# Re-grouping the layer-1 attention and routing into three block groups, with the working-buffer counts and the held-weight places rearranged to match

A Trainium2 kernel in Tile, reviewed for correctness before it was run.

## The reference

~~~python
import math
import jax, jax.numpy as jnp
from jax import lax
import numpy as np
D_MODEL = 1024
BATCH = 1
SEQ = 1024
DEPTH = 2
N_A = max(1, DEPTH // 2)
N_B = DEPTH - N_A
HGRN_HEADS = 8
HGRN_DK = D_MODEL // HGRN_HEADS
HGRN_DV = D_MODEL // HGRN_HEADS
HGRN_FDIM = HGRN_HEADS * HGRN_DK
HGRN_CHUNK = 16
SB_HEADS = 8
SB_HEAD_DIM = 128
SB_DIM = SB_HEADS * SB_HEAD_DIM
SB_QBLOCK = 128
PEER_HEADS = 4
PEER_NKEYS = 128
PEER_N = PEER_NKEYS * PEER_NKEYS
PEER_DK = 256
PEER_TOPK = 16
PEER_TOKEN_BLOCK = 128
NORM_EPS = 1e-6
kernel_name = 'hgrn2_stickbreak_peer_yoco'
def rms_norm(x, g):
    xf = x.astype(jnp.float32)
    y = xf * lax.rsqrt(jnp.mean(xf * xf, axis=-1, keepdims=True) + NORM_EPS)
    return (y * g.astype(jnp.float32)).astype(x.dtype)
def modulate(xn, shift, scale):
    return xn * (1 + scale[:, None, :]) + shift[:, None, :]
def hgrn2_mixer(xn, w_in, lb, onorm_g, w_out):
    b, s, _ = xn.shape
    nc = s // HGRN_CHUNK
    proj = xn @ w_in
    q, f, i, g = jnp.split(proj, [HGRN_FDIM, 2 * HGRN_FDIM, 2 * HGRN_FDIM + D_MODEL], axis=-1)
    lbf = lb.astype(jnp.float32)
    fgate = lbf + (1 - lbf) * jax.nn.sigmoid(f.astype(jnp.float32))
    log_f = jnp.log(fgate)
    k = 1 - fgate
    q = jax.nn.silu(q.astype(jnp.float32))
    v = i.astype(jnp.float32)
    def to_chunks(t, d):
        return t.reshape(b, nc, HGRN_CHUNK, HGRN_HEADS, d).transpose(1, 0, 3, 2, 4)
    causal = jnp.tril(jnp.ones((HGRN_CHUNK, HGRN_CHUNK), dtype=bool))
    def step(state, inp):
        qc, kc, vc, lfc = inp
        cum = jnp.cumsum(lfc, axis=2)
        last = cum[:, :, -1:, :]
        qd = qc * jnp.exp(cum)
        kd = kc * jnp.exp(-cum)
        scores = jnp.where(causal, jnp.einsum('bhtk,bhsk->bhts', qd, kd), 0.0)
        o = (jnp.einsum('bhts,bhsv->bhtv', scores, vc)
             + jnp.einsum('bhtk,bhkv->bhtv', qd, state))
        new_state = (jnp.exp(last[:, :, 0, :])[..., None] * state
                     + jnp.einsum('bhsk,bhsv->bhkv', kc * jnp.exp(last - cum), vc))
        return new_state, o
    state0 = jnp.zeros((b, HGRN_HEADS, HGRN_DK, HGRN_DV), jnp.float32)
    _, o = lax.scan(step, state0, (to_chunks(q, HGRN_DK), to_chunks(k, HGRN_DK),
                                   to_chunks(v, HGRN_DV), to_chunks(log_f, HGRN_DK)))
    o = o.transpose(1, 0, 3, 2, 4).reshape(b, s, HGRN_HEADS, HGRN_DV)
    o = o * lax.rsqrt(jnp.mean(o * o, axis=-1, keepdims=True) + NORM_EPS)
    o = o.reshape(b, s, D_MODEL) * onorm_g.astype(jnp.float32) * jax.nn.silu(g.astype(jnp.float32))
    return o.astype(xn.dtype) @ w_out
def shared_kv(h, c_act, kv_ada_w, kv_ada_b, kv_norm_g, kv_w):
    b, s, _ = h.shape
    shift, scale = jnp.split(c_act @ kv_ada_w + kv_ada_b, 2, axis=-1)
    hn = modulate(rms_norm(h, kv_norm_g), shift, scale)
    kv = (hn @ kv_w).reshape(b, s, 2, SB_HEADS, SB_HEAD_DIM)
    k = kv[:, :, 0].transpose(0, 2, 1, 3)
    v = kv[:, :, 1].transpose(0, 2, 1, 3)
    return k, v
def stick_breaking_mixer(xn, k_sh, v_sh, w_q, w_out):
    b, s, _ = xn.shape
    nq = s // SB_QBLOCK
    q = (xn @ w_q).reshape(b, s, SB_HEADS, SB_HEAD_DIM).transpose(0, 2, 1, 3) * (1.0 / math.sqrt(SB_HEAD_DIM))
    loc = jnp.arange(SB_QBLOCK)
    tri = (loc[:, None] >= loc[None, :]).astype(jnp.float32)
    outs = []
    for i in range(nq):
        nk = i + 1
        qi = q[:, :, i * SB_QBLOCK:(i + 1) * SB_QBLOCK]
        kb = k_sh[:, :, :nk * SB_QBLOCK].reshape(b, SB_HEADS, nk, SB_QBLOCK, SB_HEAD_DIM)
        vb = v_sh[:, :, :nk * SB_QBLOCK].reshape(b, SB_HEADS, nk, SB_QBLOCK, SB_HEAD_DIM)
        z = jnp.einsum('bhqd,bhnsd->bhqns', qi, kb).astype(jnp.float32)
        s_pos = jnp.arange(nk * SB_QBLOCK).reshape(nk, SB_QBLOCK)
        t_pos = i * SB_QBLOCK + loc
        mask = s_pos[None, :, :] < t_pos[:, None, None]
        log_keep = jnp.where(mask, jax.nn.log_sigmoid(-z), 0.0)
        cs_in = jnp.einsum('bhqnj,js->bhqns', log_keep, tri)
        blk = cs_in[..., 0]
        after = lax.cumsum(blk, axis=3, reverse=True) - blk
        a = jnp.where(mask, jnp.exp(z + cs_in + after[..., None]), 0.0)
        outs.append(jnp.einsum('bhqns,bhnsd->bhqd', a.astype(vb.dtype), vb))
    o = jnp.concatenate(outs, axis=2)
    o = o.transpose(0, 2, 1, 3).reshape(b, s, SB_DIM)
    return o @ w_out
def peer_ffn(xn, w_q, subkeys, u, v):
    b, s, d = xn.shape
    t = b * s
    nb = t // PEER_TOKEN_BLOCK
    xt = xn.reshape(t, d)
    qr = (xt @ w_q).reshape(t, PEER_HEADS, 2, PEER_DK // 2)
    sc = jnp.einsum('thpd,hpnd->thpn', qr, subkeys).astype(jnp.float32)
    s1, i1 = lax.top_k(sc[:, :, 0], PEER_TOPK)
    s2, i2 = lax.top_k(sc[:, :, 1], PEER_TOPK)
    cand = (s1[..., :, None] + s2[..., None, :]).reshape(t, PEER_HEADS, PEER_TOPK * PEER_TOPK)
    best, flat = lax.top_k(cand, PEER_TOPK)
    e1 = jnp.take_along_axis(i1, flat // PEER_TOPK, axis=-1)
    e2 = jnp.take_along_axis(i2, flat % PEER_TOPK, axis=-1)
    experts = (e1 * PEER_NKEYS + e2).reshape(nb, PEER_TOKEN_BLOCK, PEER_HEADS * PEER_TOPK)
    gates = jax.nn.softmax(best, axis=-1).reshape(nb, PEER_TOKEN_BLOCK, PEER_HEADS * PEER_TOPK)
    def block(args):
        xc, ec, gc = args
        hid = jnp.einsum('cd,ced->ce', xc, jnp.take(u, ec, axis=0)).astype(jnp.float32)
        w = (gc * jax.nn.gelu(hid, approximate=False)).astype(xc.dtype)
        return jnp.einsum('ce,ced->cd', w, jnp.take(v, ec, axis=0))
    out = lax.map(block, (xt.reshape(nb, PEER_TOKEN_BLOCK, d), experts, gates))
    return out.reshape(b, s, d)
def setup_inputs(seed: int = 0) -> dict:
    key = jax.random.key(seed)
    ks = jax.random.split(key, 22)
    D = D_MODEL
    def nrm(k, shape, std):
        return jax.random.normal(k, shape, jnp.float32) * std
    return {
        'x': nrm(ks[0], (BATCH, SEQ, D), 1.0),
        'c': nrm(ks[1], (BATCH, D), 1.0),
        'ada_w': nrm(ks[2], (DEPTH, D, 6 * D), 0.5 * D ** -0.5),
        'ada_b': nrm(ks[3], (DEPTH, 6 * D), 0.02),
        'norm_mix_g': 1.0 + nrm(ks[4], (DEPTH, D), 0.02),
        'norm_ffn_g': 1.0 + nrm(ks[5], (DEPTH, D), 0.02),
        'hgrn_w_in': nrm(ks[6], (N_A, D, 2 * HGRN_FDIM + 2 * D), D ** -0.5),
        'hgrn_lb_logits': nrm(ks[7], (N_A + 1, HGRN_FDIM), 0.5),
        'hgrn_onorm_g': 1.0 + nrm(ks[8], (N_A, D), 0.02),
        'hgrn_w_out': nrm(ks[9], (N_A, D, D), D ** -0.5),
        'kv_ada_w': nrm(ks[10], (D, 2 * D), 0.5 * D ** -0.5),
        'kv_ada_b': nrm(ks[11], (2 * D,), 0.02),
        'kv_norm_g': 1.0 + nrm(ks[12], (D,), 0.02),
        'kv_w': nrm(ks[13], (D, 2 * SB_DIM), D ** -0.5),
        'sb_w_q': nrm(ks[14], (N_B, D, SB_DIM), D ** -0.5),
        'sb_w_out': nrm(ks[15], (N_B, SB_DIM, D), SB_DIM ** -0.5),
        'peer_w_q': nrm(ks[16], (DEPTH, D, PEER_HEADS * PEER_DK), D ** -0.5),
        'peer_subkeys': nrm(ks[17], (DEPTH, PEER_HEADS, 2, PEER_NKEYS, PEER_DK // 2), (PEER_DK // 2) ** -0.5),
        'peer_u': nrm(ks[18], (DEPTH, PEER_N, D), D ** -0.5),
        'peer_v': nrm(ks[19], (DEPTH, PEER_N, D), PEER_HEADS ** -0.5),
        'final_norm_g': 1.0 + nrm(ks[20], (D,), 0.02),
    }
def reference(x, c, ada_w, ada_b, norm_mix_g, norm_ffn_g, hgrn_w_in, hgrn_lb_logits,
              hgrn_onorm_g, hgrn_w_out, kv_ada_w, kv_ada_b, kv_norm_g, kv_w, sb_w_q,
              sb_w_out, peer_w_q, peer_subkeys, peer_u, peer_v, final_norm_g):
    c_act = jax.nn.silu(c)
    lb_all = jnp.cumsum(jax.nn.softmax(hgrn_lb_logits.astype(jnp.float32), axis=0), axis=0)
    h = x
    k_sh = None
    v_sh = None
    for l in range(DEPTH):
        mod = c_act @ ada_w[l] + ada_b[l]
        sh1, sc1, g1, sh2, sc2, g2 = jnp.split(mod, 6, axis=-1)
        hn = modulate(rms_norm(h, norm_mix_g[l]), sh1, sc1)
        if l < N_A:
            mix = hgrn2_mixer(hn, hgrn_w_in[l], lb_all[l], hgrn_onorm_g[l], hgrn_w_out[l])
        else:
            mix = stick_breaking_mixer(hn, k_sh, v_sh, sb_w_q[l - N_A], sb_w_out[l - N_A])
        h = h + g1[:, None, :] * mix
        hn = modulate(rms_norm(h, norm_ffn_g[l]), sh2, sc2)
        h = h + g2[:, None, :] * peer_ffn(hn, peer_w_q[l], peer_subkeys[l], peer_u[l], peer_v[l])
        if l == N_A - 1:
            k_sh, v_sh = shared_kv(h, c_act, kv_ada_w, kv_ada_b, kv_norm_g, kv_w)
    return rms_norm(h, final_norm_g)
_drawn_inputs = setup_inputs
def setup_inputs(seed=0):
    import zlib
    import numpy as np
    out = dict(_drawn_inputs(seed))
    spreads = {}
    factors = {'norm_mix_g': 6.387,
     'norm_ffn_g': 37.152,
     'hgrn_lb_logits': 3.934,
     'hgrn_onorm_g': 8.0,
     'kv_ada_b': 6.29,
     'kv_norm_g': 28.028,
     'final_norm_g': 8.099}
    for name, (base, spread) in spreads.items():
        noise = np.random.default_rng([zlib.crc32(name.encode()), seed]).standard_normal(out[name].shape)
        drawn = base * np.exp(spread * noise) if base else spread * noise
        out[name] = __import__('jax').numpy.asarray(drawn.astype(out[name].dtype))
    for name, factor in factors.items():
        out[name] = (out[name] * factor).astype(out[name].dtype)
    return out
~~~

## The kernel before

This version passed the check below.

~~~python
import math
from contextlib import ExitStack, nullcontext
import numpy as np
import concourse.bass as bass
import concourse.tile as tile
from concourse import mybir
from concourse.masks import make_identity
from concourse._compat import with_exitstack
F32 = mybir.dt.float32
BF16 = mybir.dt.bfloat16
I32 = mybir.dt.int32
U32 = mybir.dt.uint32
AF = mybir.ActivationFunctionType
ALU = mybir.AluOpType
PSUM = bass.MemoryType.PSUM
DRAM = bass.MemoryType.DRAM
EPS = 1e-6
G0 = [[0, 1], [2, 3, 4], [5, 6, 7]]
G1 = [[0, 1, 2, 3], [4, 5, 6, 7]]
GH, GMAX = 3, 4
TAIL = 2
PRE = 0
FREE = 1
LEAD, RLEAD = 100, 60
NC = 2
NEG = -3.0e38
T0, PERIOD = 305.0, 207.0
W0 = [(5, 230), (250, T0 + 2 * PERIOD - 25), (T0 + 1.8 * PERIOD, T0 + 5 * PERIOD - 60)]
W1 = [(T0 + 4.7 * PERIOD, T0 + 8.2 * PERIOD), (T0 + 7.9 * PERIOD, T0 + 11.8 * PERIOD)]
@with_exitstack
def tile_model(ctx, tc, x, cin, small, ada, w_in, w_out, kvada, kvw, sbq, sbo, wq, subk, tab0, tab1, out):
    nc = tc.nc
    V, S, G, T = nc.vector, nc.scalar, nc.gpsimd, nc.tensor
    cp = ctx.enter_context(tc.tile_pool(name="cp", bufs=1))
    sp = ctx.enter_context(tc.tile_pool(name="sp", bufs=1))
    bp = ctx.enter_context(tc.tile_pool(name="bp", bufs=1))
    pp = ctx.enter_context(tc.tile_pool(name="pp", bufs=1, space=PSUM))
    dp = ctx.enter_context(tc.tile_pool(name="dp", bufs=1, space=DRAM))
    BUFS = dict(wt=4, h=8, T=2, K=2, g=7, hn2=1, hq=2, gs=1, st=1)
    PBUFS = dict(ps=2, pj=2, po=1, pq=1, va=2)
    seq = [0]
    def unit(tag, shape=(128, 1024)):
        seq[0] += 1
        return bp.tile(list(shape), F32, tag=tag, name=f"{tag}_{seq[0]}", bufs=BUFS[tag])
    spare_half = []
    def half_tile():
        if not spare_half:
            t = unit("g", (128, 2048))
            spare_half.extend([t[:, 0:1024], t[:, 1024:2048]])
        return spare_half.pop(0)
    def ktile():
        return unit("K", (128, 4096))
    def group_tile(n=GMAX):
        t = unit("T", (128, 1024 * GMAX))
        spare = [t[:, 1024 * i:1024 * i + 1024] for i in range(n, GMAX)]
        return t[:, 0:1024 * n].rearrange("p (k t) -> p k t", k=8), spare
    def parts(t):
        return [t[:, 1024 * i:1024 * i + 1024] for i in range(4)]
    def at(t):
        tc.cur_priority = int(20 * t) + 10
    def sm(tag, shape, dt=F32, bufs=2):
        seq[0] += 1
        return sp.tile(list(shape), dt, tag=tag, name=f"{tag}_{seq[0]}", bufs=bufs)
    def bank(tag="ps"):
        seq[0] += 1
        return pp.tile([128, 512], F32, tag=tag, name=f"{tag}_{seq[0]}", bufs=PBUFS[tag])
    last = {}
    def after(key):
        return tc.issue_after(last[key]) if key in last else nullcontext()
    def load(dst, ap):
        last["load"] = nc.sync.dma_start(out=dst, in_=ap).ins
    def hold(ap, places):
        if not places:
            return wload(ap)
        t = places.pop(0)
        load(t, ap)
        return t.rearrange("p (k n) -> p k n", k=8)
    def wload(ap, tag="wt", shape=(128, 8, 128)):
        t = unit(tag, shape)
        load(t if len(shape) == 2 else t.rearrange("p k n -> p (k n)"), ap)
        return t
    crow, trow = unit("wt", (128, 1024))[0:1, :], unit("wt", (128, 1024))[0:1, :]
    nc.sync.dma_start(out=crow, in_=cin)
    sml = cp.tile([128, small.shape[1]], F32, name="sml")
    nc.sync.dma_start(out=sml, in_=small)
    adab = sml[:, 8:104]
    nmg, nfg = sml[:, 104:120], sml[:, 120:136]
    kvg, kvb = sml[:, 136:144], sml[:, 144:160]
    fin = sml[:, 184:192]
    ong, lbl = sml[:, 160:168], sml[:, 168:184]
    ident = cp.tile([128, 128], F32, name="ident")
    make_identity(nc, ident)
    anti = cp.tile([128, 128], F32, name="anti")
    G.memset(anti, 0.0)
    G.affine_select(out=anti, in_=anti, compare_op=ALU.not_equal, fill=1.0, base=-127, pattern=[[1, 128]], channel_multiplier=1)
    ones = cp.tile([128, 128], F32, name="ones")
    G.memset(ones, 1.0)
    nhalf = cp.tile([128, GH, 8], F32, name="nhalf")
    G.memset(nhalf, -0.5)
    iota16 = cp.tile([128, 16], F32, name="iota16")
    G.iota(iota16, pattern=[[1, 16]], base=0, channel_multiplier=0, allow_small_or_imprecise_dtypes=True)
    amask = cp.tile([128, 128], I32, name="amask")
    neg = cp.tile([128, 1], F32, name="neg")
    G.memset(neg, -1.0)
    start = cp.tile([128, GH * 8, 16], BF16, name="start")
    G.memset(start, 0.0)
    G.memset(start[:, :, 0:1], 1.0)
    delta = cp.tile([128, 32], F32, name="delta")
    G.memset(delta, 0.0)
    for i in range(4):
        G.affine_select(out=delta, in_=delta, compare_op=ALU.not_equal, fill=1.0, base=-32 * i, pattern=[[-1, 32]], channel_multiplier=1)
    def zero_where(t, pattern, base, cm, op):
        G.affine_select(out=t, in_=t, compare_op=op, fill=0.0, base=base, pattern=pattern, channel_multiplier=cm)
    mk = []
    for lvl in range(3):
        m = sm("qr", [128, 128 * GMAX], bufs=1)[:, 0:128]
        G.memset(m, 1.0)
        if lvl == 0:
            zero_where(m, [[1, 128]], 0, -1, ALU.is_ge)
            v3 = m.rearrange("p (c j) -> p c j", j=16)
            zero_where(v3, [[-16, 8], [0, 16]], 0, 1, ALU.is_ge)
        else:
            B = 16 << (lvl - 1)
            v3 = m.rearrange("p (c two j) -> p c two j", two=2, j=B)
            G.memset(v3[:, :, 0, :], 0.0)
            z = v3[:, :, 1, :]
            n = 128 // (2 * B)
            zero_where(z, [[-2 * B, n], [0, B]], 0, 1, ALU.is_ge)
            zero_where(z, [[2 * B, n], [0, B]], B - 1, -1, ALU.is_ge)
        mi = cp.tile([128, 128], I32, name=f"mk{lvl}")
        V.tensor_copy(mi, m)
        mk.append(mi)
    m = sm("qr", [128, 128 * GMAX], bufs=1)[:, 0:128]
    G.memset(m, 0.0)
    G.affine_select(out=m, in_=m, compare_op=ALU.is_gt, fill=1.0, base=-127, pattern=[[1, 128]], channel_multiplier=1)
    V.tensor_copy(amask, m)
    NSC = 2
    scTs = []
    for i in range(NSC):
        t = cp.tile([128, 128], F32, name=f"scT{i}")
        G.memset(t, 0.0)
        scTs.append(t)
    hts = [unit("h") for _ in range(8)]
    def row_bcast(col, k0, n, tag):
        ps = bank(tag)
        for k in range(n):
            T.transpose(ps[:, 128 * k:128 * k + 128], col[:, k0 + k:k0 + k + 1].to_broadcast([128, 128]), ident)
        return ps
    S.activation(trow, crow, AF.Tanh, scale=0.5)
    V.scalar_tensor_tensor(crow, trow, 1.0, crow, op0=ALU.add, op1=ALU.mult)
    act_c = unit("hn2")
    for half in range(2):
        c = slice(512 * half, 512 * half + 512)
        ps = bank()
        T.matmul(ps, lhsT=ones[0:1, :], rhs=crow[:, c], start=True, stop=True)
        S.activation(act_c[:, c], ps, AF.Copy, scale=0.5)
    lb = cp.tile([128, 8], F32, name="lb")
    fb = cp.tile([128, 8], F32, name="fb")
    fa = cp.tile([128, 8], F32, name="fa")
    onh = cp.tile([128, 8], F32, name="onh")
    V.tensor_sub(lb, lbl[:, 0:8], lbl[:, 8:16])
    S.activation(lb, lb, AF.Sigmoid)
    V.tensor_scalar(out=fb, in0=lb, scalar1=-0.5, scalar2=0.5, op0=ALU.mult, op1=ALU.add)
    V.tensor_scalar(out=fa, in0=lb, scalar1=0.5, scalar2=0.5, op0=ALU.mult, op1=ALU.add)
    V.tensor_scalar_mul(onh, ong, 0.5)
    modc = [cp.tile([128, 48], F32, name=f"modc{l}") for l in range(2)]
    modk = cp.tile([128, 16], F32, name="modk")
    def mod_cols(dst, src_ap, n, bias, tags):
        acc = sm("macc", [128, 16])
        for g in range(n):
            w = tags[g % len(tags)]
            w = half_tile() if isinstance(w, str) else w
            load(w, src_ap[g])
            V.scalar_tensor_tensor(w, w, 1.0, act_c, op0=ALU.mult, op1=ALU.mult, accum_out=acc[:, g:g + 1])
        V.tensor_add(dst[:, 0:n], acc[:, 0:n], bias)
    LATE = ["half"]
    def mod(l, m, tags):
        mod_cols(modc[l][:, 8 * m:8 * m + 8], ada[l, 8 * m:8 * m + 8], 8, adab[:, 48 * l + 8 * m:48 * l + 8 * m + 8], tags)
    def fold_gain(scale, gain):
        V.scalar_tensor_tensor(scale, scale, 1.0, gain, op0=ALU.add, op1=ALU.mult)
    def mods_mix(l, tags):
        mod(l, 0, tags[:8])
        mod(l, 1, tags[-8:])
        fold_gain(modc[l][:, 8:16], nmg[:, 8 * l:8 * l + 8])
    def mods_ffn(l):
        mod(l, 2, LATE)
        mod(l, 3, LATE)
        mod(l, 4, LATE)
        fold_gain(modc[l][:, 32:40], nfg[:, 8 * l:8 * l + 8])
    def mods_out(l):
        mod(l, 5, LATE)
    def rstd_of(src, scratch, tag):
        n = len(scratch)
        ss = sm(f"ss_{tag}", [128, 2])
        for i, t in enumerate(scratch):
            S.activation(t, src[:, 1024 // n * i:1024 // n * (i + 1)], AF.Square, accum_out=ss[:, i:i + 1])
        r = sm(f"rstd_{tag}", [128, 1])
        if n == 2:
            G.tensor_tensor(out=ss[:, 0:1], in0=ss[:, 0:1], in1=ss[:, 1:2], op=ALU.add)
        G.tensor_scalar(out=r, in0=ss[:, 0:1], scalar1=1.0 / 1024, scalar2=EPS, op0=ALU.mult, op1=ALU.add)
        G.tensor_tensor(out=r, in0=r, in1=nhalf[:, 0, 0:1], op=ALU.pow)
        return r
    def normed(h, dst):
        r = rstd_of(h, [dst], "mix")
        S.activation(dst, h, AF.Copy, scale=r)
        return dst
    def normed_blocks(blocks):
        return [normed(hts[b], t) for b, t in zip(blocks, parts(ktile()))]
    def norm_T(hs, dst, scale, shift, rev=False):
        for half in range(2):
            ps = bank()
            for j in range(4):
                k = 4 * half + j
                if rev:
                    T.matmul(ps[:, 128 * j:128 * j + 128], lhsT=hs[:, 128 * k:128 * k + 128], rhs=anti, start=True, stop=True)
                else:
                    T.transpose(ps[:, 128 * j:128 * j + 128], hs[:, 128 * k:128 * k + 128], ident)
            for j in range(4):
                k = 4 * half + j
                src = ps[:, 128 * j:128 * j + 128]
                if j % 2:
                    last["norm"] = S.activation(dst[:, k, :], src, AF.Identity, scale=scale[:, k:k + 1], bias=shift[:, k:k + 1]).ins
                else:
                    V.tensor_scalar(out=dst[:, k, :], in0=src, scalar1=scale[:, k:k + 1], scalar2=shift[:, k:k + 1], op0=ALU.mult, op1=ALU.add)
    def blk(i):
        return slice(128 * i, 128 * i + 128)
    def mix_row(l, half):
        g = unit("gs", (128, 512))
        S.copy(g, row_bcast(modc[l], 16 + 4 * half, 4, "ps"))
        return g
    def mix_out(oT, blocks, w_ap, l, t0, t1):
        n = len(blocks)
        at(t0)
        for half in range(2):
            at(t0 + (t1 - t0) * half / 2)
            gsb = mix_row(l, half)
            ws = [wload(w_ap[4 * half + c]) for c in range(4)]
            for i, b in enumerate(blocks):
                at(t0 + (t1 - t0) * (half * n + i) / (2 * n))
                ps = bank()
                for c in range(4):
                    for k in range(8):
                        T.matmul(ps[:, blk(c)], lhsT=oT[:, k, blk(i)], rhs=ws[c][:, k, :], start=(k == 0), stop=(k == 7))
                V.tensor_tensor(out=ps, in0=gsb, in1=ps, op=ALU.mult)
                hh = hts[b][:, 512 * half:512 * half + 512]
                V.tensor_tensor(out=hh, in0=hh, in1=ps, op=ALU.add)
    state = unit("st", (128, 8, 128))
    G.memset(state, 0.0)
    R = {}
    sc_i = [0]
    def hgrn_group(blocks, t0, t1):
        at(t0)
        d = t1 - t0
        n = len(blocks)
        hT, _ = group_tile(n)
        for b in blocks:
            if b in G0[0]:
                load(hts[b], x[blk(b), :])
            else:
                with tc.issue_after(last["w_in"]):
                    load(hts[b], x[blk(b), :])
        with after("norm0"):
            hss = normed_blocks(blocks)
        for i, hs in enumerate(hss):
            norm_T(hs, hT[:, :, blk(i)], modc[0][:, 8:16], modc[0][:, 0:8])
        oT, spare = group_tile(n)
        last["w_in"] = last["load"]
        r8 = sm("r8", [128, GH, 8])
        for hd in range(8):
            at(t0 + 0.67 * d * hd / 8)
            hgrn_head(n, hd, hT, oT, r8, [])
            if hd == 3:
                gsb = [mix_row(0, 0)]
            if hd % 4 == 3:
                norm_heads(n, hd // 4, oT, r8)
        last["w_in"] = last["load"]
        mix_route(oT, blocks, gsb, spare, t0 + 0.67 * d, t1)
    def mix_route(oT, blocks, gsb, spare, t0, t1):
        n = len(blocks)
        d = t1 - t0
        when = [t0 + d * (0.2 + 0.8 * i / n) for i in range(n)]
        at(t0)
        hT, spare2 = group_tile(n)
        held = spare + spare2 + parts(ktile())
        early_ws = []
        if blocks == G0[0]:
            work = [hts[7 - i] for i in range(n)]
            early_ws = hts[2:6]
        else:
            p = parts(ktile())
            work = p[:n]
            held += hts[blocks[-1] + 1:] + p[n:]
            early_ws = held[8:]
        ws = []
        def part_mix(half, i):
            b = blocks[i]
            ps = bank()
            for c in range(4):
                for k in range(8):
                    T.matmul(ps[:, blk(c)], lhsT=oT[:, k, blk(i)], rhs=ws[c][:, k, :], start=(k == 0), stop=(k == 7))
            V.tensor_tensor(out=ps, in0=gsb[half], in1=ps, op=ALU.mult)
            hh = hts[b][:, 512 * half:512 * half + 512]
            V.tensor_tensor(out=hh, in0=hh, in1=ps, op=ALU.add)
        early = 1 if len(held) >= 8 else n
        for half in range(2):
            at(t0)
            ws[:] = [hold(w_out[4 * half + c], early_ws if half else []) for c in range(4)]
            if half == 0:
                for i in range(n):
                    part_mix(0, i)
                gsb.append(mix_row(0, 1))
        for i in range(early):
            part_mix(1, i)
        wqs = []
        for j in range(8):
            at(when[0])
            wqs.append(hold(wq[0, j], held))
        skt = wload(subk[0])
        last["wq"] = last["load"]
        for i, b in enumerate(blocks):
            if early <= i + 1 < n:
                at(when[i] + 0.1 * d / n)
                part_mix(1, i + 1)
            at(when[i])
            with after("norm") if i else nullcontext():
                hs = normed(hts[b], work[i])
            norm_T(hs, hT[:, :, blk(i)], modc[0][:, 32:40], modc[0][:, 24:32])
            sc = work[i].rearrange("p (j m) -> p j m", j=8)
            for j in range(8):
                ps = bank("pj")
                for k in range(8):
                    T.matmul(ps[:, 0:128], lhsT=wqs[j][:, k, :], rhs=hT[:, k, blk(i)], start=(k == 0), stop=(k == 7))
                qr = sm("qr", [128, 128 * GMAX], bufs=1)
                S.copy(qr[:, 0:128], ps[:, 0:128])
                ps = bank()
                T.matmul(ps[:, 0:128], lhsT=qr[:, 0:128], rhs=skt[:, j, :], start=True, stop=True)
                c = S.copy(sc[:, j], ps[:, 0:128])
                if i == 0 and j == 7:
                    norm7.append(c.ins)
                if i == 0 and j == FREE:
                    last["norm0"] = c.ins
                    norm00.append(c.ins)
            with after("best") if i else nullcontext():
                best_of(0, b, sc)
            best0.append(last["best"])
    def best_of(l, b, sc):
        eg = sm("eg", [128, 2, 64], bufs=GMAX)
        for j in range(8):
            if j % 2 == 0:
                s, ix = sm("s", [128, 2, 16]), sm("ix", [128, 2, 16], U32)
            top16(s[:, j % 2, :], ix[:, j % 2, :], sc[:, j], sc[:, j])
            if j % 2:
                pick(eg, j // 2, s, ix)
        R[l, b] = route(l, b, eg)
    def norm_heads(n, half, oT, r8):
        r = r8[:, 0:n, 4 * half:4 * half + 4]
        V.tensor_scalar(out=r, in0=r, scalar1=1.0 / 128, scalar2=EPS, op0=ALU.mult, op1=ALU.add)
        G.tensor_tensor(out=r, in0=r, in1=nhalf[:, 0:n, 0:4], op=ALU.pow)
        for i in range(n):
            ps = bank()
            for j in range(4):
                T.transpose(ps[:, blk(j)], r8[:, i, 4 * half + j:4 * half + j + 1].to_broadcast([128, 128]), ident)
            o = oT[:, 4 * half:4 * half + 4, blk(i)]
            last["tail"] = V.tensor_tensor(out=o, in0=o, in1=ps.rearrange("p (a t) -> p a t", a=4), op=ALU.mult).ins
    def hgrn_head(n, hd, hT, oT, r8, tags):
        W = 128 * n
        kt = ktile()
        q1, q2, q3, q0, k0, P, kd, k1, vv, k2 = (kt[:, 128 * GH * i:128 * GH * i + W] for i in range(10))
        thq, thf, thg = q1, q2, q3
        fg, kk, k3, kT = k0, k1, P, P
        gt = oT[:, hd, 0:W]
        sq = k2
        for m in range(4):
            w = wload(w_in[hd, m], tags[m] if m < len(tags) else "wt")
            ps = bank("pj")
            pw = ps[:, 0:W]
            if m != 2:
                for k in range(8):
                    T.matmul(pw, lhsT=w[:, k, :], rhs=hT[:, k, 0:W], start=(k == 0), stop=(k == 7))
            else:
                for i in range(n):
                    for k in range(8):
                        T.matmul(ps[:, blk(i)], lhsT=hT[:, k, blk(i)], rhs=w[:, k, :], start=(k == 0), stop=(k == 7))
            if m == 0:
                S.activation(thf, pw, AF.Tanh, scale=0.5)
                S.activation(fg, thf, AF.Identity, scale=fb[:, hd:hd + 1], bias=fa[:, hd:hd + 1])
                V.tensor_scalar_max(fg, fg, lb[:, hd:hd + 1])
                S.activation(kk, fg, AF.Copy, scale=-0.5, bias=0.5)
                V.tensor_tensor_scan(out=P, data0=start[:, 0:8 * n].rearrange("p c j -> p (c j)"), data1=fg, initial=1.0, op0=ALU.max, op1=ALU.mult)
                V.reciprocal(out=kd, in_=P)
                V.tensor_tensor(out=kd, in0=kd, in1=kk, op=ALU.mult)
            elif m == 1:
                S.activation(thq, pw, AF.Tanh, scale=0.5)
                V.scalar_tensor_tensor(q0, thq, 1.0, pw, op0=ALU.add, op1=ALU.mult)
                V.tensor_tensor(out=q0, in0=q0, in1=P, op=ALU.mult)
            elif m == 2:
                S.copy(vv, pw)
            else:
                S.activation(thg, pw, AF.Tanh, scale=0.5)
                V.scalar_tensor_tensor(gt, thg, 1.0, pw, op0=ALU.add, op1=ALU.mult)
        F = sm("F", [128, 6, GH * 8], bufs=1)
        L32, L64, L128 = sm("L32", [128, GH * 4]), sm("L64", [128, GH * 2]), sm("L128", [128, GH])
        Pc = P.rearrange("p (c two j) -> p c two j", two=2, j=16)
        Le, Lo = Pc[:, :, 0, 15], Pc[:, :, 1, 15]
        a32, a64 = (t.rearrange("p (c two) -> p c two", two=2)[:, 0:m] for t, m in ((L32, 2 * n), (L64, n)))
        G.tensor_tensor(out=L32[:, 0:4 * n], in0=Le, in1=Lo, op=ALU.mult)
        G.tensor_tensor(out=L64[:, 0:2 * n], in0=a32[:, :, 0], in1=a32[:, :, 1], op=ALU.mult)
        G.tensor_tensor(out=L128[:, 0:n], in0=a64[:, :, 0], in1=a64[:, :, 1], op=ALU.mult)
        def fac(i, a):
            return F[:, i, 0:8 * n].rearrange("p (m a c) -> p m a c", a=2, c=a)
        f1, g1, f2, g2, f3, g3 = fac(0, 1), fac(3, 1), fac(1, 2), fac(4, 2), fac(2, 4), fac(5, 4)
        f1w, g1w, f2w, g2w = fac(0, 2), fac(3, 2), fac(1, 4), fac(4, 4)
        G.memset(f1[:, :, 0, 0], 1.0)
        G.tensor_copy(f1[:, :, 1, 0], Le)
        G.tensor_copy(g1[:, :, 0, 0], L32[:, 0:4 * n])
        G.tensor_copy(g1[:, :, 1, 0], Lo)
        for t, tw, g, gw, L, m, c in ((f2, f1w, g2, g1w, a32, 2 * n, 2), (f3, f2w, g3, g2w, a64, n, 4)):
            G.tensor_copy(t[:, :, 0, :], tw[:, :, 0, :])
            G.tensor_tensor(out=t[:, :, 1, :], in0=tw[:, :, 1, :], in1=L[:, :, 0:1].to_broadcast([128, m, c]), op=ALU.mult)
            G.tensor_copy(g[:, :, 1, :], gw[:, :, 1, :])
            G.tensor_tensor(out=g[:, :, 0, :], in0=gw[:, :, 0, :], in1=L[:, :, 1:2].to_broadcast([128, m, c]), op=ALU.mult)
        def scaled(eng, o, i, f):
            r = "p (c j) -> p c j"
            eng.tensor_tensor(out=o.rearrange(r, j=16), in0=i.rearrange(r, j=16), in1=f.to_broadcast([128, 8 * n, 16]), op=ALU.mult)
        scaled(V, k0, kd, P.rearrange("p (c j) -> p c j", j=16)[:, :, 15:16])
        scaled(G, q1, q0, F[:, 0, 0:8 * n, None])
        scaled(G, k1, kd, F[:, 3, 0:8 * n, None])
        scaled(G, q2, q0, F[:, 1, 0:8 * n, None])
        scaled(G, k2, kd, F[:, 4, 0:8 * n, None])
        scaled(G, q3, q0, F[:, 2, 0:8 * n, None])
        scaled(G, k3, kd, F[:, 5, 0:8 * n, None])
        pk = bank()
        for i in range(n):
            T.transpose(pk[:, blk(i)], k3[:, blk(i)], ident)
        S.copy(kT, pk[:, 0:W])
        hp = bank("po")
        po, pss = hp[:, 0:384], hp[:, 384:384 + GH]
        for i in range(n):
            c = blk(i)
            c0 = slice(128 * i, 128 * i + 64)
            c1 = slice(128 * i + 64, 128 * i + 128)
            ps = bank()
            T.matmul(ps[:, 0:128], lhsT=kd[:, c], rhs=q0[:, c], start=True, stop=True)
            T.matmul(ps[:, 128:256], lhsT=k0[:, c], rhs=q0[:, c], start=True, stop=True)
            T.matmul(ps[:, 256:384], lhsT=k1[:, c], rhs=q1[:, c], start=True, stop=True)
            T.matmul(ps[0:64, 384:448], lhsT=k2[:, c0], rhs=q2[:, c1], start=True, stop=True)
            sT = scTs[sc_i[0] % NSC]
            sc_i[0] += 1
            for lvl in range(3):
                V.copy_predicated(sT, mk[lvl], ps[:, 128 * lvl:128 * lvl + 128])
            S.copy(sT[0:64, 64:128], ps[0:64, 384:448])
            T.matmul(po[:, c], lhsT=vv[:, c], rhs=sT, start=True, stop=False)
            T.matmul(po[:, c], lhsT=state[:, hd, :], rhs=q3[:, c], start=False, stop=True)
            pst = bank()[:, 0:128]
            T.matmul(pst, lhsT=kT[:, c], rhs=vv[:, c], start=True, stop=True)
            V.scalar_tensor_tensor(state[:, hd, :], state[:, hd, :], L128[:, i:i + 1], pst, op0=ALU.mult, op1=ALU.add)
        S.activation(sq, po[:, 0:W], AF.Square)
        V.scalar_tensor_tensor(oT[:, hd, 0:W], po[:, 0:W], onh[:, hd:hd + 1], gt, op0=ALU.mult, op1=ALU.mult)
        for i in range(n):
            T.matmul(pss[:, i:i + 1], lhsT=sq[:, blk(i)], rhs=ones[:, 0:1], start=True, stop=True)
        V.tensor_copy(r8[:, 0:n, hd], pss[:, 0:n])
    norm00, norm7, best0 = [], [], []
    def route_group(l, blocks, t0, t1):
        at(t0)
        n = len(blocks)
        skt = wload(subk[l])
        hT, _ = group_tile()
        for i, hs in enumerate(normed_blocks(blocks)):
            norm_T(hs, hT[:, :, blk(i)], modc[l][:, 32:40], modc[l][:, 24:32])
        t = ktile()
        sc = [t[:, 1024 * i:1024 * i + 1024].rearrange("p (j m) -> p j m", j=8) for i in range(n)]
        for j in range(8):
            at(t0 + 0.4 * (t1 - t0) * j / 8)
            w = wload(wq[l, j])
            ps = bank("pj")
            for k in range(8):
                T.matmul(ps[:, 0:128 * n], lhsT=w[:, k, :], rhs=hT[:, k, 0:128 * n], start=(k == 0), stop=(k == 7))
            qr = sm("qr", [128, 128 * GMAX], bufs=1)
            S.copy(qr[:, 0:128 * n], ps[:, 0:128 * n])
            ps = bank()
            for i in range(n):
                T.matmul(ps[:, blk(i)], lhsT=qr[:, blk(i)], rhs=skt[:, j, :], start=True, stop=True)
            for i in range(n):
                S.copy(sc[i][:, j], ps[:, blk(i)])
        for i, b in enumerate(blocks):
            at(t0 + (t1 - t0) * (0.1 + 0.9 * i / n))
            best_of(l, b, sc[i])
    def top16(val, idx, src, work):
        V.max(out=val[:, 0:8], in_=src)
        V.max_index(out=idx[:, 0:8], in_max=val[:, 0:8], in_values=src)
        V.match_replace(out=work, in_to_replace=val[:, 0:8], in_values=src, imm_value=NEG)
        V.max(out=val[:, 8:16], in_=work)
        V.max_index(out=idx[:, 8:16], in_max=val[:, 8:16], in_values=work)
    def pick(eg, h, s, ix):
        cand = sm("cand", [128, 16, 16], bufs=1)
        V.tensor_tensor(out=cand, in0=s[:, 0, :, None].to_broadcast([128, 16, 16]), in1=s[:, 1, None, :].to_broadcast([128, 16, 16]), op=ALU.add)
        src = cand.rearrange("p a b -> p (a b)")
        flat = sm("flat", [128, 16], U32)
        top16(eg[:, 1, 16 * h:16 * h + 16], flat, src, src)
        ixf, hlf = sm("ixf", [128, 2, 16]), sm("hlf", [128, 2, 16])
        V.tensor_copy(ixf, ix)
        hl = sm("hl", [128, 2, 16], U32)
        V.tensor_scalar(out=hl[:, 0], in0=flat, scalar1=4, op0=ALU.logical_shift_right, scalar2=None)
        V.tensor_scalar(out=hl[:, 1], in0=flat, scalar1=15, op0=ALU.bitwise_and, scalar2=None)
        V.tensor_copy(hlf, hl)
        oh = sm("oh", [128, 2, 16, 16], bufs=1)
        V.tensor_tensor(out=oh, in0=hlf[:, :, :, None].to_broadcast([128, 2, 16, 16]), in1=iota16[:, None, None, :].to_broadcast([128, 2, 16, 16]), op=ALU.is_equal)
        V.tensor_tensor(out=oh, in0=oh, in1=ixf[:, :, None, :].to_broadcast([128, 2, 16, 16]), op=ALU.mult)
        e12 = sm("e12", [128, 2, 16])
        V.tensor_reduce(out=e12, in_=oh, axis=mybir.AxisListType.X, op=ALU.add)
        last["best"] = V.scalar_tensor_tensor(eg[:, 0, 16 * h:16 * h + 16], e12[:, 0], 128.0, e12[:, 1], op0=ALU.mult, op1=ALU.add).ins
    def route(l, b, eg):
        best = eg[:, 1, :].rearrange("p (h k) -> p h k", h=4)
        mx = sm("mx", [128, 4])
        V.tensor_copy(mx, best[:, :, 0])
        V.tensor_tensor(out=best, in0=best, in1=mx[:, :, None].to_broadcast([128, 4, 16]), op=ALU.subtract)
        S.activation(best, best, AF.Exp)
        sm4 = sm("sm4", [128, 4])
        V.tensor_reduce(out=sm4, in_=best, axis=mybir.AxisListType.X, op=ALU.add)
        V.reciprocal(out=sm4, in_=sm4)
        V.tensor_tensor(out=best, in0=best, in1=sm4[:, :, None].to_broadcast([128, 4, 16]), op=ALU.mult)
        return eg
    def spread(l, b):
        eg = R[l, b]
        ps = bank("pq")
        p4 = ps[:, 0:128].rearrange("p (a q i) -> p a q i", a=2, q=4)
        for q in range(4):
            for j in range(4):
                T.matmul(p4[32 * j:32 * j + 32, :, q, :], lhsT=ident[:, 32 * q:32 * q + 32], rhs=eg[:, :, 16 * j:16 * j + 16], start=True, stop=True)
        ev = sm("ev", [128, 4, 16], I32)
        V.tensor_copy(ev, p4[:, 0])
        gt = sm("gt", [128, 4, 16])
        V.tensor_copy(gt, p4[:, 1])
        return ev, gt
    hn2s, hqs, idx, gates, finrow, vas = {}, {}, {}, {}, [], {}
    def full_row(col, t):
        for k in (0, 4):
            S.copy(t[:, 128 * k:128 * k + 512], row_bcast(col, k, 4, "pq"))
        return t
    def quarter_rows(col):
        t = sm("bg", [128, 256], bufs=1)
        for k in (0, 4):
            ps = row_bcast(col, k, 4, "pq")
            for c in (k // 2, k // 2 + 1):
                p = slice(32 * c, 32 * c + 32)
                S.copy(t[p, :], ps[p, 256 * (c % 2):256 * (c % 2) + 256])
        return t
    def peer_input(l, b):
        h = hts[b]
        hn2 = unit("hn2")
        r = rstd_of(h, [hn2], "ffn")
        if l + b:
            for half_ in range(2):
                c = slice(512 * half_, 512 * half_ + 512)
                V.scalar_tensor_tensor(hn2[:, c], h[:, c], r, row_bcast(modc[l], 32 + 4 * half_, 4, "pq"), op0=ALU.mult, op1=ALU.mult)
                V.tensor_tensor(out=hn2[:, c], in0=hn2[:, c], in1=row_bcast(modc[l], 24 + 4 * half_, 4, "pq"), op=ALU.add)
        else:
            S.activation(hn2, h, AF.Copy, scale=r)
            G.tensor_tensor(out=hn2, in0=hn2, in1=first_rows[0], op=ALU.mult)
            G.tensor_tensor(out=hn2, in0=hn2, in1=first_rows[1], op=ALU.add)
        hn2s[l, b] = hn2
    def pos(l, b, i):
        return T0 + PERIOD * (8 * l + b + i / 64) - LEAD
    def peer_start(l, b):
        at(pos(l, b, 0) - RLEAD)
        if l == b == 1:
            finrow.append(full_row(fin, unit("st")))
        peer_input(l, b)
        idx[l, b] = spread(l, b)
    def peer_rep(l, b, q):
        at(pos(l, b, 16 * q) - (20 if q else RLEAD))
        hn2 = hn2s[l, b]
        t = unit("hq")
        for j in range(4):
            S.copy(t[32 * j:32 * j + 32, :], hn2[32 * q:32 * q + 32, :])
        hqs[l, b, q] = t
        if b == q == 0:
            gates[l] = quarter_rows(modc[l][:, 40:48])
    def peer_quarter(l, b, q):
        tab = (tab0, tab1)[l]
        hq = hqs.pop((l, b, q))
        ev, gt = idx[l, b]
        h = hts[b]
        va = bank("va")
        for c in range(0, 16, NC):
            at(pos(l, b, 16 * q + c))
            if c % 4 == 0:
                dg = sm("dg", [128, 4, 32])
                V.tensor_tensor(out=dg, in0=delta[:, None, :].to_broadcast([128, 4, 32]), in1=gt[:, q, c:c + 4, None].to_broadcast([128, 4, 32]), op=ALU.mult)
            hid, wt, sel = sm("hid", [128, NC], bufs=4), sm("w", [128, NC], bufs=3), sm("sel", [128, NC, 32], bufs=3)
            ts = []
            for k in range(NC):
                t = unit("g", (128, 2048))
                G.indirect_dma_start(out=t, out_offset=None, in_=tab, in_offset=bass.IndirectOffsetOnAxis(ap=ev[:, q, c + k:c + k + 1], axis=0))
                u = t[:, 0:1024]
                V.scalar_tensor_tensor(u, u, 1.0, hq, op0=ALU.mult, op1=ALU.mult, accum_out=hid[:, k:k + 1])
                ts.append(t)
            S.activation(wt, hid, AF.Gelu)
            for k in range(NC):
                S.activation(sel[:, k, :], dg[:, c % 4 + k, :], AF.Copy, scale=wt[:, k:k + 1])
            for k in range(NC):
                for m in range(4):
                    T.matmul(va[32 * m:32 * m + 32, 0:256], lhsT=sel[:, k, :], rhs=ts[k][:, 1024 + 256 * m:1280 + 256 * m], start=(c + k == 0), stop=(c + k == 15))
        V.tensor_tensor(out=va[:, 0:256], in0=gates[l], in1=va[:, 0:256], op=ALU.mult)
        for m in range(4):
            hh = h[32 * q:32 * q + 32, 256 * m:256 * m + 256]
            V.tensor_tensor(out=hh, in0=hh, in1=va[32 * m:32 * m + 32, 0:256], op=ALU.add)
        if q == 3 and l == 1:
            r = rstd_of(h, [bank("pq"), bank("pq")], "out")
            V.scalar_tensor_tensor(h, h, r, finrow[0], op0=ALU.mult, op1=ALU.mult)
            nc.sync.dma_start(out=out[blk(b), :], in_=h)
    kD = dp.tile([8, 128, 8, 128], F32, name="kD")
    vD = dp.tile([8, 128, 8, 128], F32, name="vD")
    def attn_group(blocks, t0, t1):
        at(t0)
        d = t1 - t0
        n = len(blocks)
        W = 128 * n
        r0 = 7 - blocks[-1]
        old = slice(r0 + n, 8)
        hs = normed_blocks(blocks)
        hT, _ = group_tile()
        for i in range(n):
            norm_T(hs[i], hT[:, :, blk(i)], modc[1][:, 8:16], modc[1][:, 0:8])
        qT, _ = group_tile()
        for j in range(8):
            at(t0 + d * (0.02 + 0.09 * j / 8))
            w = wload(sbq[j])
            ps = bank("pj")
            for k in range(8):
                T.matmul(ps[:, 0:W], lhsT=w[:, k, :], rhs=hT[:, k, 0:W], start=(k == 0), stop=(k == 7))
            S.copy(qT[:, j, 0:W], ps[:, 0:W])
        hT, _ = group_tile()
        for i in range(n):
            norm_T(hs[i], hT[:, :, blk(n - 1 - i)], modk[:, 8:16], modk[:, 0:8], rev=True)
        for hd in range(8):
            at(t0 + d * (0.12 + 0.58 * hd / 8))
            kt = ktile()
            kh, vh, th, st = parts(kt)
            kh, vh = (t.rearrange("p (a t) -> p a t", a=8) for t in (kh, vh))
            for j, t, spill in ((hd, kh, kD), (8 + hd, vh, vD)):
                w = wload(kvw[j])
                if blocks[0] > 0:
                    nc.sync.dma_start(out=t[:, old, :], in_=spill[hd, :, old, :])
                ps = bank("pj")
                if j < 8:
                    for k in range(8):
                        T.matmul(ps[:, 0:W], lhsT=w[:, k, :], rhs=hT[:, k, 0:W], start=(k == 0), stop=(k == 7))
                else:
                    for i in range(n):
                        for k in range(8):
                            T.matmul(ps[:, blk(i)], lhsT=hT[:, k, blk(i)], rhs=w[:, k, :], start=(k == 0), stop=(k == 7))
                S.copy(t[:, r0:r0 + n, :], ps[:, 0:W].rearrange("p (i t) -> p i t", i=n))
                if blocks[-1] < 7:
                    nc.sync.dma_start(out=spill[hd, :, r0:r0 + n, :], in_=t[:, r0:r0 + n, :])
            for i, b in enumerate(blocks):
                attn_head(b, qT[:, hd, blk(i)], kh, vh, th, st)
        mix_out(qT, blocks, sbo, 1, t0 + 0.7 * d, t0 + 0.8 * d)
        route_group(1, blocks, t0 + 0.8 * d, t1)
    def attn_head(b, qT, kh, vh, th, st):
        n = b + 1
        L = 128 * n
        for h0 in range(0, n, 4):
            m = min(4, n - h0)
            ps = bank("pj")
            i0 = 7 - b + h0
            o = ps[:, 0:128 * m]
            T.matmul(o, lhsT=qT, rhs=kh[:, i0:i0 + m, :].rearrange("p a t -> p (a t)"), start=True, stop=True)
            S.activation(th[:, 128 * h0:128 * (h0 + m)], o, AF.Tanh, scale=0.5 / math.sqrt(128.0))
        V.copy_predicated(th[:, 0:128], amask, neg.to_broadcast([128, 128]))
        V.memset(st[:, 0:1], 1.0)
        V.tensor_scalar(out=st[:, 1:L], in0=th[:, 0:L - 1], scalar1=-0.5, scalar2=0.5, op0=ALU.mult, op1=ALU.add)
        V.tensor_tensor_scan(out=st[:, 1:L], data0=st[:, 1:L], data1=ones[:, 0:1].to_broadcast([128, L - 1]), initial=1.0, op0=ALU.mult, op1=ALU.mult)
        V.scalar_tensor_tensor(th[:, :L], th[:, :L], 1.0, st[:, :L], op0=ALU.add, op1=ALU.mult)
        po = bank("po")
        for h0 in range(0, n, 4):
            m = min(4, n - h0)
            ps = bank()
            for j in range(m):
                T.transpose(ps[:, blk(j)], th[:, blk(h0 + j)], ident)
            S.copy(st[:, 128 * h0:128 * (h0 + m)], ps[:, 0:128 * m])
        for j in range(n):
            T.matmul(po[:, 0:128], lhsT=vh[:, 7 - b + j, :], rhs=st[:, blk(j)], start=(j == 0), stop=(j == n - 1))
        S.activation(qT, po[:, 0:128], AF.Copy, scale=0.5)
    def late_mods():
        mods_out(0)
        mod_cols(modk, kvada, 16, kvb, LATE)
        fold_gain(modk[:, 8:16], kvg)
        mods_mix(1, LATE)
        mod(1, 2, LATE)
        for m in range(3, 6 - TAIL):
            mod(1, m, LATE)
    def tail_mods():
        with after("tail"), after("wq"):
            for m in range(6 - TAIL, 6):
                mod(1, m, LATE)
            fold_gain(modc[1][:, 32:40], nfg[:, 8:16])
    at(0)
    mods_mix(0, ["half"] * 8 + hts[2:] + parts(ktile())[:2])
    at(30)
    mods_ffn(0)
    at(60)
    late_mods()
    for grp, w in zip(G0, W0):
        hgrn_group(grp, *w)
        if grp is G0[0]:
            at(240)
            tail_mods()
    at(200)
    t = unit("g", (128, 2048))
    first_rows = [full_row(modc[0][:, c:c + 8], t[:, 1024 * i:1024 * i + 1024]) for i, c in enumerate((32, 24))]
    order = [(l, b) for l in range(2) for b in range(8)]
    with tc.issue_after(norm00[0]):
        peer_start(*order[0])
    peer_rep(*order[0], 0)
    for n, (l, b) in enumerate(order):
        for q in range(4):
            if q < 3:
                peer_rep(l, b, q + 1)
            elif n < 15:
                peer_start(*order[n + 1])
                peer_rep(*order[n + 1], 0)
            peer_quarter(l, b, q)
        for grp, w in zip(G1, W1):
            if l == 0 and grp[-1] == b:
                attn_group(grp, *w)
def chunked(w):
    k, n = w.shape
    return w.reshape(8, 128, n // 128, 128).transpose(2, 1, 0, 3).reshape(n // 128, 128, 1024)
def chunked_cols(w):
    k, n = w.shape
    return w.T.reshape(n // 128, 128, 1024)
def cols(v):
    return v.reshape(-1, 128).T
def layout(x, c, ada_w, ada_b, norm_mix_g, norm_ffn_g, hgrn_w_in, hgrn_lb_logits, hgrn_onorm_g, hgrn_w_out,
           kv_ada_w, kv_ada_b, kv_norm_g, kv_w, sb_w_q, sb_w_out, peer_w_q, peer_subkeys, peer_u, peer_v, final_norm_g):
    small = np.concatenate([cols(c), cols(ada_b), cols(norm_mix_g), cols(norm_ffn_g), cols(kv_norm_g), cols(kv_ada_b),
                            cols(hgrn_onorm_g), cols(hgrn_lb_logits), cols(final_norm_g)], axis=1)
    win = chunked(hgrn_w_in[0]).reshape(4, 8, 128, 1024)[[1, 0, 2, 3]].transpose(1, 0, 2, 3)
    return [
        x.reshape(1024, 1024), c, small, np.stack([chunked_cols(ada_w[0]), chunked_cols(ada_w[1])]), win, chunked(hgrn_w_out[0]),
        chunked_cols(kv_ada_w), chunked(kv_w), chunked(sb_w_q[0]), chunked(sb_w_out[0]),
        np.stack([chunked(peer_w_q[0]), chunked(peer_w_q[1])]),
        peer_subkeys.transpose(0, 4, 1, 2, 3).reshape(2, 128, 1024),
        np.concatenate([peer_u[0], peer_v[0]], axis=1), np.concatenate([peer_u[1], peer_v[1]], axis=1),
    ]
_NAMES = ["x", "c", "small", "ada", "w_in", "w_out", "kvada", "kvw", "sbq", "sbo", "wq", "subk", "tab0", "tab1"]
def build(nc, arrs):
    import concourse.tile as _tile
    feed, args = {}, []
    def put(name, a):
        a = np.ascontiguousarray(a)
        feed[f"in_{name}_dram"] = a
        return nc.dram_tensor(f"in_{name}_dram", a.shape, mybir.dt.from_np(a.dtype), kind="ExternalInput").ap()
    for name, a in zip(_NAMES, arrs):
        if isinstance(a, tuple):
            args.append(tuple(put(f"{name}{i}", p) for i, p in enumerate(a)))
        else:
            args.append(put(name, a))
    args.append(nc.dram_tensor("out_0_dram", (1024, 1024), F32, kind="ExternalOutput").ap())
    with _tile.TileContext(nc, schedule_with_timeline_sim=True) as tc:
        tile_model(tc, *args)
    return feed
def kernel(**inputs):
    import concourse.bacc as _bacc
    from concourse.bass_utils import run_bass_kernel_spmd as _run
    arrs = layout(**{k: np.asarray(v) for k, v in inputs.items()})
    nc = _bacc.Bacc("TRN2", target_bir_lowering=False, num_devices=1)
    feed = build(nc, arrs)
    r = _run(nc, [feed], core_ids=[0])
    return r.results[0]["out_0_dram"].reshape(1, 1024, 1024)
~~~

## The change

The change splits the layer-1 attention and routing work into groups of three, three and two blocks instead of two groups of four, so each group can start sooner and overlap more of the expert gathers. `GMAX` falls to 3, which shrinks the `T` tiles. That space and one `g` slot pay for a third `K` slot. In the HGRN routing phase, the places for held weights that the narrower `T` tiles no longer offer come from an extra `K` tile for the first two groups.

~~~diff
--- before.py
+++ after.py
@@ -15,19 +15,19 @@
 PSUM = bass.MemoryType.PSUM
 DRAM = bass.MemoryType.DRAM
 EPS = 1e-6
 G0 = [[0, 1], [2, 3, 4], [5, 6, 7]]
-G1 = [[0, 1, 2, 3], [4, 5, 6, 7]]
-GH, GMAX = 3, 4
+G1 = [[0, 1, 2], [3, 4, 5], [6, 7]]
+GH, GMAX = 3, 3
 TAIL = 2
 PRE = 0
 FREE = 1
 LEAD, RLEAD = 100, 60
 NC = 2
 NEG = -3.0e38
 T0, PERIOD = 305.0, 207.0
 W0 = [(5, 230), (250, T0 + 2 * PERIOD - 25), (T0 + 1.8 * PERIOD, T0 + 5 * PERIOD - 60)]
-W1 = [(T0 + 4.7 * PERIOD, T0 + 8.2 * PERIOD), (T0 + 7.9 * PERIOD, T0 + 11.8 * PERIOD)]
+W1 = [(T0 + 4.7 * PERIOD, T0 + 7.7 * PERIOD), (T0 + 7.2 * PERIOD, T0 + 10.7 * PERIOD), (T0 + 9.7 * PERIOD, T0 + 13.6 * PERIOD)]
 @with_exitstack
 def tile_model(ctx, tc, x, cin, small, ada, w_in, w_out, kvada, kvw, sbq, sbo, wq, subk, tab0, tab1, out):
     nc = tc.nc
     V, S, G, T = nc.vector, nc.scalar, nc.gpsimd, nc.tensor
@@ -35,9 +35,9 @@
     sp = ctx.enter_context(tc.tile_pool(name="sp", bufs=1))
     bp = ctx.enter_context(tc.tile_pool(name="bp", bufs=1))
     pp = ctx.enter_context(tc.tile_pool(name="pp", bufs=1, space=PSUM))
     dp = ctx.enter_context(tc.tile_pool(name="dp", bufs=1, space=DRAM))
-    BUFS = dict(wt=4, h=8, T=2, K=2, g=7, hn2=1, hq=2, gs=1, st=1)
+    BUFS = dict(wt=4, h=8, T=2, K=3, g=6, hn2=1, hq=2, gs=1, st=1)
     PBUFS = dict(ps=2, pj=2, po=1, pq=1, va=2)
     seq = [0]
     def unit(tag, shape=(128, 1024)):
         seq[0] += 1
@@ -282,8 +282,10 @@
         at(t0)
         hT, spare2 = group_tile(n)
         held = spare + spare2 + parts(ktile())
         early_ws = []
+        if blocks != G0[2]:
+            held += parts(ktile())
         if blocks == G0[0]:
             work = [hts[7 - i] for i in range(n)]
             early_ws = hts[2:6]
         else:
@@ -300,9 +302,9 @@
                     T.matmul(ps[:, blk(c)], lhsT=oT[:, k, blk(i)], rhs=ws[c][:, k, :], start=(k == 0), stop=(k == 7))
             V.tensor_tensor(out=ps, in0=gsb[half], in1=ps, op=ALU.mult)
             hh = hts[b][:, 512 * half:512 * half + 512]
             V.tensor_tensor(out=hh, in0=hh, in1=ps, op=ALU.add)
-        early = 1 if len(held) >= 8 else n
+        early = 1 if len(held) > 8 else n
         for half in range(2):
             at(t0)
             ws[:] = [hold(w_out[4 * half + c], early_ws if half else []) for c in range(4)]
             if half == 0:
@@ -343,9 +345,9 @@
             with after("best") if i else nullcontext():
                 best_of(0, b, sc)
             best0.append(last["best"])
     def best_of(l, b, sc):
-        eg = sm("eg", [128, 2, 64], bufs=GMAX)
+        eg = sm("eg", [128, 2, 64], bufs=4)
         for j in range(8):
             if j % 2 == 0:
                 s, ix = sm("s", [128, 2, 16]), sm("ix", [128, 2, 16], U32)
             top16(s[:, j % 2, :], ix[:, j % 2, :], sc[:, j], sc[:, j])
~~~

## The check

The check is the build for the chip, then a run in the instruction-level simulator with its race detector on. The run must end, and the outputs must be finite and agree with the reference within bounds. The ways it can end:

A. it passes
B. a data race: two accesses to the same memory (SBUF, PSUM or DRAM) that nothing orders, a PSUM bank conflict among them
C. a semaphore race: a wait that different increments can meet, or an increment or clear that is not ordered with a wait and can change what the wait sees
D. deadlock or hang: instructions wait on each other for ever, whether the build finds the cycle, the simulator stops, or the run times out
E. NaN or inf turns up in an output or on the way
F. wrong values: finite, but they differ from the reference by more than the check allows
G. a read of memory that was never written or still holds another tile's data, or an access out of bounds
H. the build refuses the kernel: no space, an operand or instruction that the hardware rules do not allow, or a check of the builder such as low-precision accumulation
I. the chip stops the program with an error

## The review, before the run

**Space.** In bytes per partition, `T`, `K` and `g` took 2×16384 + 2×16384 + 7×8192 = 122880. They now take 2×12288 + 3×16384 + 6×8192 = 122880. `qr` shrinks by 512 bytes, and `eg` keeps four slots through `bufs=4`. `PBUFS` still sums to eight banks. Since the earlier version fitted, this one does.

**Shapes.** `group_tile()` now gives `[128, 8, 384]`, and the widest group uses columns 0:384. The two-block group uses 0:256 and never reads the rest. `hgrn_head` needs 10×384 = 3840 of the 4096 columns of `K`. `qr` is 384 wide, enough for `128 * n`. A 384-column fp32 output stays inside one PSUM bank, which the Trainium skill's page "PSUM — Partial Sum Buffer" puts at 512 values.

**Held weights.**
- `G0[0]`: one spare, one spare and two `K` tiles make 10 places. Eight are popped for `wq`. `early_ws = hts[2:6]` and `work` on `hts[7]`, `hts[6]` are disjoint from them.
- `G0[1]`: no spares, 4+4 from `K`, then `hts[5:8]` and `p[3:]`, making 12. `early_ws = held[8:]` is a copy of the last four, and `held.pop(0)` takes the first eight, so no place is used twice.
- `G0[2]`: 4+1 = 5 places, so `early` is 3 and every `part_mix(1, i)` precedes the `wq` loads. Three `wq` chunks and `skt` then use exactly the four `wt` slots.
- `early` has the same value for each group as before.

**`K` slots.** `G0[1]` is the tightest point: `p` and both held tiles live together, exactly three slots. `p` is written first, through the load into `p[3]`, then the held pair. Each takes a slot freed by a finished head. None of the three needs a further `K` tile before its release. The next group's `normed_blocks` comes later in tag order and waits for the last block's projections. In attention, the `sc` tile can wait a long time while the other two slots serve the next group.

**`eg` rotation.** Tile `(l, b)` reuses the slot of the tile four earlier. `(1,2)` waits for `spread(0,6)`, `(1,4)` for `spread(1,0)`, `(1,5)` for `spread(1,1)` and `(1,7)` for `spread(1,3)`. Some of those spreads are traced after the waiting `best_of`. The expert path between them uses `pq`, `va`, `g`, `hn2`, `hq`, `ev` and similar tags, which attention and routing do not hold. The needed routes lie in earlier groups, so the wait has no cycle.

**`T` slots and `g`.** At most two `T` tiles are live in attention, since the query `hT` is finished before the reversed `hT` is needed. Six `g` slots cover `first_rows` and two gathers at a time. The number of `half_tile` requests stays even.

**Key and value spill, the place that deserves the least trust.** Group 0 writes rows 5:8 of `kD` and `vD`. Group 1 loads 5:8 and writes 2:5. Group 2 loads `old = slice(2, 8)`, the union of two earlier writes, and computes 0:2. Reversed placement gives r0+n−1−i = 7−b, matching `i0 = 7 - b + h0`, so every row read is computed or loaded. A load over two writers is new, as is a group that both loads and spills. These are ordinary accesses to a DRAM tile, whose history orders reads after every overlapping write. The disjoint rows 2:5 and 5:8 need no order.

**Trace order.** `grp[-1] == b` fires after blocks 2, 5 and 7 of layer 0. `R[1,0]` exists before `peer_start(1,0)` at block 7, `R[1,3]` is set after block 5 and `R[1,6]` after block 7. `hts[b]` has its layer-0 expert sum before `attn_group` reads it. The windows in `W1` only set priorities.

**Numerics.** Each block's sums keep their order, so rounding does not change materially.

Chances: A 0.88, B 0.02, C 0.01, D 0.04, E 0.005, F 0.015, G 0.01, H 0.015, I 0.005.

Forecast: A

## The result

The version passed the check.

## An earlier try

An earlier version of this change deadlocked:

~~~text
DeadlockException: Deadlock detected!
Tile F_863_5079 (needed by I-5086, InstMemset from kernel.py::413) is waiting for a slot of tag 'F' of pool 'sp' (bufs=1); all of that tag's slots are held by F_842_4925.
Tile wt_613_3869 (needed by I-3870, InstDMACopy from kernel.py::71) is waiting for a slot of tag 'wt' of pool 'bp' (bufs=4); all of that tag's slots are held by wt_608_3818, wt_609_3820, wt_610_3822, wt_611_3824.
Tile hn2_1774_9708 (needed by I-9710, InstActivation from kernel.py::196) is waiting for a slot of tag 'hn2' of pool 'bp' (bufs=1); all of that tag's slots are held by hn2_1580_8813.
Tile qr_623_3953 (needed by I-3954, InstTensorCopy from kernel.py::334) is waiting for a slot of tag 'qr' of pool 'sp' (bufs=1); all of that tag's slots are held by qr_620_3939.
Tile pj_628_3972 (needed by I-3973, InstMatmult from kernel.py::332) is waiting for a slot of tag 'pj' of pool 'pp' (bufs=2); all of that tag's slots are held by pj_622_3944, pj_625_3958.
Tile hq_1682_9286 (needed by I-9287, InstTensorCopy from kernel.py::575) is waiting for a slot of tag 'hq' of pool 'bp' (bufs=2); all of that tag's slots are held by hq_1590_8864, hq_1636_9075.
[cut]
~~~

From that version to this one:

~~~diff
--- before.py
+++ after.py
@@ -283,6 +283,8 @@
         hT, spare2 = group_tile(n)
         held = spare + spare2 + parts(ktile())
         early_ws = []
+        if blocks != G0[2]:
+            held += parts(ktile())
         if blocks == G0[0]:
             work = [hts[7 - i] for i in range(n)]
             early_ws = hts[2:6]
@@ -301,7 +303,7 @@
             V.tensor_tensor(out=ps, in0=gsb[half], in1=ps, op=ALU.mult)
             hh = hts[b][:, 512 * half:512 * half + 512]
             V.tensor_tensor(out=hh, in0=hh, in1=ps, op=ALU.add)
-        early = 1 if len(held) >= 8 else n
+        early = 1 if len(held) > 8 else n
         for half in range(2):
             at(t0)
             ws[:] = [hold(w_out[4 * half + c], early_ws if half else []) for c in range(4)]
@@ -344,7 +346,7 @@
                 best_of(0, b, sc)
             best0.append(last["best"])
     def best_of(l, b, sc):
-        eg = sm("eg", [128, 2, 64], bufs=GMAX)
+        eg = sm("eg", [128, 2, 64], bufs=4)
         for j in range(8):
             if j % 2 == 0:
                 s, ix = sm("s", [128, 2, 16]), sm("ix", [128, 2, 16], U32)
~~~

## Which parts matter

Each of these was run through the same check:

- the change without its part at lines 19 to 20 (from `G1 = [[0, 1, 2, 3], [4, 5, 6, 7]]`) of the kernel before: was refused by the build ("ValueError: Not enough space for pool "bp" with 194 kb per partition, max_allocated=0 in MemoryType.SB. There was 186.75 kb per partition left /   Pool allocated at kernel.py:36 /   line 771, in kernel: feed = build(nc, arrs)")
- the change without its part at lines 347 to 347 (from `eg = sm("eg", [128, 2, 64], bufs=GMAX)`) of the kernel before: passed the check

## Why

**Held-weight places in `mix_route`.** This is where the earlier try stopped, and the tile numbers identify the group. Every `unit`, `sm` and `bank` call adds one to `seq`.

In the earlier try, `G0[1]` had four `K` places, `hts[5:8]` and `p[3:]`, which is eight.
- `early_ws = held[8:]` was therefore empty, while `len(held) >= 8` still gave `early = 1`.
- The second half's four `w_out` chunks took all four `wt` slots: `wt_608` to `wt_611`.
- `part_mix(1, 0)` took 612. All eight `wq` chunks went into held places and took no number, so `skt = wload(subk[0])` is `wt_613`, the printed waiter.

Neither other group leaves a gap of exactly one number there. Both had `early = n`, so more `ps` tiles would come between.

Counting on through trip `i` = 0 agrees with the message. `part_mix(1, 1)` is 614, the two statistics 615 and 616, the two `norm_T` banks 617 and 618. Then `j` = 0 takes 619 to 621, with `qr_620` as the held `qr`. `qr_623` belongs to `j` = 1, `pj_622` and `pj_625` to `j` = 1 and 2, and the waiting `pj_628` to `j` = 3.

In code order, the four `w_out` loads come first, then `skt`, then trip 0's score matmuls that read `skt`, then `part_mix(1, 2)` in trip 1. That last call is the final reader of the `w_out` chunks. Its `ps` bank follows trip 0's score banks in tag order, and those are first written by matmuls that read `skt`. So `skt` waits for slots that only work behind `skt` can free.

This version gives `G0[1]` twelve places. `early_ws` holds four, so the second `w_out` half leaves `wt` alone and `skt` finds a slot. `G0[0]` has ten places and puts that half in `hts[2:6]`. `G0[2]` has five, `early` is 3, and three `wq` chunks plus `skt` fill four `wt` slots after the mix is done.

**Which edits carry it.**
- With the present counts of 10, 12 and 5, `len(held) > 8` and `len(held) >= 8` agree, so by reading the comparison is inert here.
- By the same reading, the comparison alone would have set `early = n` for eight places and broken the printed cycle. Neither edit was run without the other.
- The `eg` line is not needed: with `bufs=GMAX`, that is three, the check still passed.

**Space.** `bp` adds up to 186 kb, from `wt` 16, `h` 32, `T` 24, `K` 48, `g` 48, `hn2` 4, `hq` 8, `gs` 2 and `st` 4. Leaving `GMAX` at 4 adds 8 kb for the two `T` tiles, giving the 194 kb that the build refused against 186.75. By the same sum, `g=7` beside `K=3` would also reach 194 (not run).

**`K` slots.** `G0[1]` needs three at once: the one behind `p`, first written by the load into `p[3]`, and the held pair. That is exactly `K=3`. With `K=2` the third would wait for one of the two others in the same routing phase (not run).

**Spill.** Group 2 loads `old = slice(2, 8)`, the rows 5:8 and 2:5 written by the first two groups, and computes 0:2. The race detector accepted this load over two writers.

**Not settled.** The message is cut, so the other waiters, such as `F_863_5079`, are only presumed to be consequences. The effect of the new `W1` windows on time was not shown.

## On a chip

No run on a chip is shown. The spill through `kD` and `vD` is the place to compare first: the Trainium skill's page "DMA: Bandwidth & Descriptors" says that placing a dependent transfer on the same queue does not order it and that only the completion semaphore does, so the reload rests on the waits that Tile emits. Whether the three groups are faster on a chip rests on nothing shown.

## The review in hindsight

The forecast was right. The step that decided it was the count of held places per group, above all "making 12" for `G0[1]`, with `early_ws = held[8:]` as the last four. That is exactly where the earlier try had failed with eight.

One real flaw: the review closed that item with "no place is used twice". It counted the `wt` slots only for `G0[2]`. For `G0[1]` it never said that `skt` needs a free `wt` slot while `part_mix(1, 2)` is still outstanding, which is the dependency that deadlocked earlier. The four `early_ws` places close it, but the review did not draw that line.

It named the spill as the place deserving least trust. The narrower margin lay in the `wt` and `K` slots of `mix_route`. Its argument on `eg` was sound, and the left-out run shows that three slots also pass.

## What to carry to other kernels

When a tile is narrowed, look for code that lends out its unused columns. Here the narrower `T` tile took two places from `G0[1]` in the earlier try, and a threshold at exactly eight then chose a path that needed a fifth `wt` slot. Recount every branch that depends on the number of lent places, and for each tag add the tiles still awaiting a later reader to the next tile requested. Also add up the pool in bytes: here 186 kb fitted, and 194 kb was refused with 186.75 left.
